# Final layer norm of the last layer: finer hand-off of the output rows between VectorE, ScalarE, GpSimd and the output DMAs

A Trainium2 kernel in raw Bass, reviewed for correctness before it was run.

## The reference

~~~python
import jax, jax.numpy as jnp
from jax import lax
import numpy as np
D_MODEL = 1024
BATCH = 1
SEQ = 512
DEPTH = 2
GRID_W = 64
N_FOURIER_GROUPS = 4
FOURIER_GROUP_DIM = 128
D_FOURIER = N_FOURIER_GROUPS * FOURIER_GROUP_DIM
N_Q_HEADS = 8
N_KV_HEADS = 2
HEAD_DIM = 64
D_ATTN = N_Q_HEADS * HEAD_DIM
D_KV = N_KV_HEADS * HEAD_DIM
ROPE_AXIS_DIM = HEAD_DIM // 2
ROPE_THETA = 10000.0
Q_BLOCK = 128
D_GATE = D_MODEL
SPLITS = [D_FOURIER,
          D_FOURIER + D_ATTN,
          D_FOURIER + D_ATTN + D_KV,
          D_FOURIER + D_ATTN + 2 * D_KV,
          D_FOURIER + D_ATTN + 2 * D_KV + D_GATE]
D_IN_PROJ = D_FOURIER + D_ATTN + 2 * D_KV + 2 * D_GATE
PEER_HEADS = 8
PEER_N_KEYS = 128
PEER_N_EXPERTS = PEER_N_KEYS * PEER_N_KEYS
PEER_TOPK = 16
PEER_QUERY_DIM = 256
PEER_HALF = PEER_QUERY_DIM // 2
PEER_TOKEN_BLOCK = 128
DEEPNORM_ALPHA = (2.0 * DEPTH) ** 0.25
DEEPNORM_BETA = (8.0 * DEPTH) ** -0.25
LN_EPS = 1e-5
RMS_EPS = 1e-6
kernel_name = "hybrid_fnet_gqa_peer_deepnorm_encoder"
def layer_norm(x, g, b):
    xf = x.astype(jnp.float32)
    mu = jnp.mean(xf, axis=-1, keepdims=True)
    xc = xf - mu
    var = jnp.mean(xc * xc, axis=-1, keepdims=True)
    return (xc * lax.rsqrt(var + LN_EPS) * g + b).astype(x.dtype)
def rms_norm(x, g):
    xf = x.astype(jnp.float32)
    ms = jnp.mean(xf * xf, axis=-1, keepdims=True)
    return (xf * lax.rsqrt(ms + RMS_EPS) * g).astype(x.dtype)
def axial_rope_tables(seq_len, dtype):
    rows = seq_len // GRID_W
    row_id = jnp.repeat(jnp.arange(rows, dtype=jnp.float32), GRID_W)
    col_id = jnp.tile(jnp.arange(GRID_W, dtype=jnp.float32), rows)
    inv_freq = 1.0 / (ROPE_THETA ** (jnp.arange(0, ROPE_AXIS_DIM, 2, dtype=jnp.float32) / ROPE_AXIS_DIM))
    ang_r = row_id[:, None] * inv_freq[None, :]
    ang_c = col_id[:, None] * inv_freq[None, :]
    ang = jnp.concatenate([ang_r, ang_r, ang_c, ang_c], axis=-1)
    return jnp.cos(ang).astype(dtype), jnp.sin(ang).astype(dtype)
def apply_axial_rope(x, cos, sin):
    xr = x.reshape(*x.shape[:-1], 2, 2, ROPE_AXIS_DIM // 2)
    rot = jnp.concatenate([-xr[..., 1:2, :], xr[..., 0:1, :]], axis=-2).reshape(x.shape)
    return x * cos[None, :, None, :] + rot * sin[None, :, None, :]
def fourier_mix(xf):
    b, s, _ = xf.shape
    xg = xf.reshape(b, s, N_FOURIER_GROUPS, FOURIER_GROUP_DIM).astype(jnp.float32)
    y = jnp.fft.fft2(xg, axes=(1, 3), norm="ortho").real
    return y.reshape(b, s, D_FOURIER).astype(xf.dtype)
def block_attention(q, k, v):
    b, s = q.shape[:2]
    nblk = s // Q_BLOCK
    grp = N_Q_HEADS // N_KV_HEADS
    qb = q.reshape(b, nblk, Q_BLOCK, N_KV_HEADS, grp, HEAD_DIM).transpose(1, 0, 3, 4, 2, 5)
    kt = k.transpose(0, 2, 1, 3)
    vt = v.transpose(0, 2, 1, 3)
    scale = HEAD_DIM ** -0.5
    def one_block(qblk):
        sc = jnp.einsum('bkgqd,bksd->bkgqs', qblk, kt).astype(jnp.float32) * scale
        p = jax.nn.softmax(sc, axis=-1)
        return jnp.einsum('bkgqs,bksd->bkgqd', p.astype(vt.dtype), vt)
    o = lax.map(one_block, qb)
    return o.transpose(1, 0, 4, 2, 3, 5).reshape(b, s, D_ATTN)
def peer_ffn(x, w_query, sub_keys, u_tab, v_tab):
    b, s, d = x.shape
    xt = x.reshape((b * s) // PEER_TOKEN_BLOCK, PEER_TOKEN_BLOCK, d)
    def one_block(xc):
        q = (xc @ w_query).reshape(-1, PEER_HEADS, 2, PEER_HALF)
        s1 = jnp.einsum('thd,hkd->thk', q[:, :, 0], sub_keys[:, 0]).astype(jnp.float32)
        s2 = jnp.einsum('thd,hkd->thk', q[:, :, 1], sub_keys[:, 1]).astype(jnp.float32)
        v1, i1 = lax.top_k(s1, PEER_TOPK)
        v2, i2 = lax.top_k(s2, PEER_TOPK)
        cand = (v1[..., :, None] + v2[..., None, :]).reshape(*v1.shape[:-1], PEER_TOPK * PEER_TOPK)
        cidx = (i1[..., :, None] * PEER_N_KEYS + i2[..., None, :]).reshape(*i1.shape[:-1], PEER_TOPK * PEER_TOPK)
        sv, pos = lax.top_k(cand, PEER_TOPK)
        eidx = jnp.take_along_axis(cidx, pos, axis=-1)
        gate = jax.nn.softmax(sv, axis=-1)
        u = u_tab[eidx]
        act = jax.nn.gelu(jnp.einsum('thkd,td->thk', u, xc), approximate=False)
        w = gate.astype(act.dtype) * act
        vv = v_tab[eidx]
        return jnp.einsum('thk,thkd->td', w, vv)
    return lax.map(one_block, xt).reshape(b, s, d)
def setup_inputs(seed: int = 0) -> dict:
    key = jax.random.key(seed)
    ks = jax.random.split(key, 20)
    nrm = jax.random.normal
    f32 = jnp.float32
    x = nrm(ks[0], (BATCH, SEQ, D_MODEL), f32)
    ln0_g = 1.0 + 0.02 * nrm(ks[1], (D_MODEL,), f32)
    ln0_b = 0.02 * nrm(ks[2], (D_MODEL,), f32)
    w_in = nrm(ks[3], (DEPTH, D_MODEL, D_IN_PROJ), f32) * D_MODEL ** -0.5
    b_gate = 0.01 * nrm(ks[4], (DEPTH, 2, D_MODEL), f32)
    q_norm_g = 1.0 + 0.02 * nrm(ks[5], (DEPTH, HEAD_DIM), f32)
    k_norm_g = 1.0 + 0.02 * nrm(ks[6], (DEPTH, HEAD_DIM), f32)
    w_branch_fourier = nrm(ks[7], (DEPTH, D_FOURIER, D_MODEL), f32) * D_FOURIER ** -0.5
    w_branch_attn = nrm(ks[8], (DEPTH, D_ATTN, D_MODEL), f32) * D_ATTN ** -0.5
    w_out = nrm(ks[9], (DEPTH, D_MODEL, D_MODEL), f32) * (DEEPNORM_BETA * D_MODEL ** -0.5)
    ln1_g = 1.0 + 0.02 * nrm(ks[10], (DEPTH, D_MODEL), f32)
    ln1_b = 0.02 * nrm(ks[11], (DEPTH, D_MODEL), f32)
    peer_w_query = nrm(ks[12], (DEPTH, D_MODEL, PEER_HEADS * PEER_QUERY_DIM), f32) * D_MODEL ** -0.5
    peer_sub_keys = nrm(ks[13], (DEPTH, PEER_HEADS, 2, PEER_N_KEYS, PEER_HALF), f32) * PEER_HALF ** -0.5
    peer_u = nrm(ks[14], (DEPTH, PEER_N_EXPERTS, D_MODEL), f32) * D_MODEL ** -0.5
    peer_v = nrm(ks[15], (DEPTH, PEER_N_EXPERTS, D_MODEL), f32) * (DEEPNORM_BETA * PEER_HEADS ** -0.5)
    ln2_g = 1.0 + 0.02 * nrm(ks[16], (DEPTH, D_MODEL), f32)
    ln2_b = 0.02 * nrm(ks[17], (DEPTH, D_MODEL), f32)
    return {"x": x, "ln0_g": ln0_g, "ln0_b": ln0_b, "w_in": w_in, "b_gate": b_gate,
            "q_norm_g": q_norm_g, "k_norm_g": k_norm_g,
            "w_branch_fourier": w_branch_fourier, "w_branch_attn": w_branch_attn,
            "w_out": w_out, "ln1_g": ln1_g, "ln1_b": ln1_b,
            "peer_w_query": peer_w_query, "peer_sub_keys": peer_sub_keys,
            "peer_u": peer_u, "peer_v": peer_v, "ln2_g": ln2_g, "ln2_b": ln2_b}
def reference(x, ln0_g, ln0_b, w_in, b_gate, q_norm_g, k_norm_g, w_branch_fourier,
              w_branch_attn, w_out, ln1_g, ln1_b, peer_w_query, peer_sub_keys,
              peer_u, peer_v, ln2_g, ln2_b):
    b, s, _ = x.shape
    x = layer_norm(x, ln0_g, ln0_b)
    cos, sin = axial_rope_tables(s, x.dtype)
    for l in range(DEPTH):
        h = x @ w_in[l]
        xf, q, k, v, g_f, g_a = jnp.split(h, SPLITS, axis=-1)
        y_f = fourier_mix(xf) @ w_branch_fourier[l]
        q = apply_axial_rope(rms_norm(q.reshape(b, s, N_Q_HEADS, HEAD_DIM), q_norm_g[l]), cos, sin)
        k = apply_axial_rope(rms_norm(k.reshape(b, s, N_KV_HEADS, HEAD_DIM), k_norm_g[l]), cos, sin)
        v = v.reshape(b, s, N_KV_HEADS, HEAD_DIM)
        y_a = block_attention(q, k, v) @ w_branch_attn[l]
        mixed = jax.nn.sigmoid(g_f + b_gate[l, 0]) * y_f + jax.nn.sigmoid(g_a + b_gate[l, 1]) * y_a
        x = layer_norm(DEEPNORM_ALPHA * x + mixed @ w_out[l], ln1_g[l], ln1_b[l])
        y_p = peer_ffn(x, peer_w_query[l], peer_sub_keys[l], peer_u[l], peer_v[l])
        x = layer_norm(DEEPNORM_ALPHA * x + y_p, ln2_g[l], ln2_b[l])
    return x
_drawn_inputs = setup_inputs
def setup_inputs(seed=0):
    import zlib
    import numpy as np
    out = dict(_drawn_inputs(seed))
    spreads = {}
    factors = {'b_gate': 8.0, 'q_norm_g': 8.0, 'k_norm_g': 8.0}
    for name, (base, spread) in spreads.items():
        noise = np.random.default_rng([zlib.crc32(name.encode()), seed]).standard_normal(out[name].shape)
        drawn = base * np.exp(spread * noise) if base else spread * noise
        out[name] = __import__('jax').numpy.asarray(drawn.astype(out[name].dtype))
    for name, factor in factors.items():
        out[name] = (out[name] * factor).astype(out[name].dtype)
    return out
~~~

## The kernel before

This version passed the check below.

Parts that the change does not touch are left out, as marked.

~~~python
from contextlib import ExitStack
import concourse.bass as bass
from concourse import mybir
F32 = mybir.dt.float32
F32R = mybir.dt.float32r
F16 = mybir.dt.float16
U32 = mybir.dt.uint32
ALU = mybir.AluOpType
ACT = mybir.ActivationFunctionType
AX_X = mybir.AxisListType.X
P = 128
S, D, DEPTH = 512, 1024, 2
TB, KD = S // P, D // P
GROUPS = 4
HEADS, KV_HEADS, HD = 8, 2, 64
PAIRS = HEADS // KV_HEADS
NORMED = HEADS + KV_HEADS
QKV = (HEADS + 2 * KV_HEADS) * HD
RH, KEYS, TOPK = 8, 128, 16
ALPHA = (2.0 * DEPTH) ** 0.25
LN_EPS, RMS_EPS = 1e-5, 1e-6
SCALE = float(HD) ** -0.5
LOWEST = -3.0e38
GATE_SCALE = 2.0 ** 15
LEVELS = [TOPK * n for n in range(5)]
PIECE = 2048
LANDINGS, SPLITS = 2, 2
CG = 4
HOTS = 4
NG = KEYS // CG
P_Q, P_XF, P_KV, P_DFT = 0, 2, 4, 5
P_GF, P_WF, P_GA, P_WA, P_OUT = 6, 10, 12, 16, 18
P_QUERY, P_TAB = 22, 30
NP = P_TAB + 4 * NG
EG = 14
E_BEFORE = 12
E_WITHIN = 2 * EG - E_BEFORE
KEYS_BESIDE = [0, 2]
E_EXP = 6
A_FIRST, A_PIECES = P_TAB + 4, E_BEFORE - 2 + E_WITHIN
assert A_FIRST % 2 == 0 and A_PIECES % 2 == 0
W_FIRST = 4
assert E_WITHIN == 2 * (S // 64)
BLOCK_ORDER = [(0, 0), (1, 0), (0, 1), (1, 1), (2, 0), (3, 0), (2, 1), (3, 1)]
P_VA = P_TAB + 2 * EG
P_UV = P_VA + 2 * (EG - 1)
V_LAST = NP - 2
assert P_UV + 4 * (NG - EG) == V_LAST and EG % 2 == 0 and NP % 2 == 0
SG = NG - EG - 1
S_UP = P_TAB + 2 * EG
S_FIRST = S_UP + 2
S_DOWN = S_FIRST + 2 * SG
S_LAST = S_DOWN + 2 * EG
NS = S_LAST + 2
assert SG % 2 == 1 and NS == NP - 2 * SG and A_FIRST + A_PIECES == S_FIRST
P1, P2, P3, P5, P4, P7, P6 = range(7)
SEVEN = [P1, P2, P3, P5, P4, P7, P6]
UNIT_SLOT = [2, 3, 0, 1, 0, 1, 2]
UNIT_BLOCK = [(0, 0), (1, 0), (1, 1), (0, 0), (1, 0), (0, 1), (1, 1)]
A11, A12, A22 = range(3)
S1, S2, S3, S4 = range(4)
UNIT_RAW = {P1: A11, P2: A12, P4: A22}
UNIT_SUM = {P3: S4, P5: S1, P7: S3, P6: S2}
HALF = S // 2
NCOS = HALF + 2
T_MID, T_SIN = 2 * NCOS, 3 * NCOS
C_IDENT, C_IOTA, C_DFT, C_COS, C_SIN = 0, 128, 256, 512, 768
N_CONST = 1024
# ... lines 69 to 85 left out
def build(nc, x, stream, keys, ln0, ln1, ln2, qk_gain, gate_bias, consts, out):
    ctx = ExitStack()
    with ctx:
        def sb(name, shape, dt=F32):
            return ctx.enter_context(nc.sbuf_tensor(name, shape, dt))
        def sem(name):
            return ctx.enter_context(nc.semaphore(name))
        def tally(name, pre, per):
            return Tally(sem(name), pre, per)
        X = sb("X", [P, TB, D])
# ... lines 96 to 100 left out
        C = sb("C", [P, N_CONST])
        LNP = sb("LNP", [P, 2, D])
        QKG = sb("QKG", [P, 2, HD])
        GB = sb("GB", [P, 2, KD])
# ... lines 105 to 149 left out
        PT = [overlay(f"PT{i}", kib, [P, TB, S]) for i, kib in enumerate((58, 66, 24))]
# ... lines 151 to 197 left out
        bank = [ctx.enter_context(nc.psum_tensor(f"bank{i}", [P, S], F32)) for i in range(8)]
        early_acts = nc.dram_tensor("early_acts", [EG * CG, P, S], F32, kind="Internal").ap()
        dense = nc.dram_tensor("dense_gates", [NG, P, S, CG], F32, kind="Internal").ap()
# ... lines 201 to 288 left out
        t_added = tally("t_added", 0, 4 * SG)
        s_added = tally("s_added", 0, 6 * SG)
        s_high = tally("s_high", 0, 6 * SG)
        s_bank = tally("s_bank", 0, 2 * SG)
        s_low = tally("s_low", 0, 2 * SG)
        seven_done = tally("seven_done", 1, 7 * SG)
        seven_added = tally("seven_added", 7, 7 * SG)
        scaled = tally("scaled", 0, TB)
        gate_tail = tally("gate_tail", 0, 2)
        acc_zero = tally("acc_zero", 0, 1)
        acc_step = tally("acc_step", 0, 6)
        first_halves = tally("first_halves", 0, 3)
        y_resid = tally("y_resid", 0, 2 * TB)
        x_centred = sem("x_centred")
        x_scaled = sem("x_scaled")
        x_out = sem("x_out")
        out_done = sem("out_done")
        dve_step = sem("dve_step")
        went_on = sem("went_on")
        FILL = [("gf", m) for m in range(KD)] + [("wf", m) for m in range(KD)] + [("ga", m) for m in range(KD)]
        FILL_LEN = {"gf": KD, "wf": GROUPS, "ga": KD}
        FILL_DFT, FILL_Q, FILL_QK, FILL_FIRST, FILL_LAST, FILL_TURNED, FILL_VALUES = 10, 12, 4, 4, 4, 3, 4
        FILL_HALF = 4
        FILL_END = [sum(FILL_LEN[k] for k, _ in FILL[:i + 1]) for i in range(len(FILL))]
        beside = FILL_END[-1] - FILL_DFT - FILL_Q - FILL_QK - FILL_FIRST - FILL_LAST - FILL_TURNED - FILL_VALUES
        FILL_STEP = [FILL_FIRST] + [beside * (u + 1) // 30 - beside * u // 30 for u in range(30)] + [FILL_LAST]
        FILL_UNIT = [-3 if e <= FILL_DFT else -2 if e <= FILL_DFT + FILL_Q else -1 if e <= FILL_DFT + FILL_Q + FILL_QK else
                     min(sum(FILL_DFT + FILL_Q + FILL_QK + sum(FILL_STEP[:u + 1]) < e for u in range(32)), 31) for e in FILL_END]
        FILL_PER = {"gf": 2, "wf": 4, "ga": 2}
        fill_done = tally("fill_done", 0, sum(m % FILL_PER[k] != FILL_PER[k] - 1 for k, m in FILL))
        def filled(layer, i):
# ... lines 320 to 323 left out
        Y_UNITS = [0, 1, 2, 3]
        def by_block(tbs):
            return [(tb, h) for tb in tbs for h in range(2)]
        def by_half(tbs):
            return [(tb, h) for h in range(2) for tb in tbs]
        def stacked(i):
# ... lines 330 to 348 left out
        TURN_LOW, TURN_HIGH = [0, 1, 2, 3], [4, 5, 6, 7]
        TURN_WITHIN = {(1, 1): 2, (0, 2): 3}
        XF_BANK = [4, 5, 6, 7]
        CHAN_BANK = [6, 2, 3, 4, 5]
        COS_BANK, SIN_BANK = [7, 6, 2, 4], [0, 1, 3, 5]
        @block.sync
        def _(sp):
            flat = stream.rearrange("l n p w -> (l n) p w")
            for s in range(LANDINGS):
                for tb in (2 * s, 2 * s + 1):
                    sp.dma_start(X[:, tb, :], x[tb * P:(tb + 1) * P]).then_inc(x_in[tb], 16)
                if s == 0:
                    sp.dma_start(LNP[:], ln0.partition_broadcast(P)).then_inc(ln_in.sem, 16)
                sp.dma_start(landing[s][:], flat[s]).then_inc(landed[s], 16)
                if s == 0:
                    sp.dma_start(C[:], consts).then_inc(const_in, 16)
            def rounds(first, end, ahead):
                with sp.Fori(first, end) as r:
                    for s in range(LANDINGS):
                        sp.wait_ge(split.sem, r * (2 * LANDINGS) + 2 * (s - LANDINGS + 1 + ahead))
                        sp.dma_start(landing[s][:], flat[r * LANDINGS + s]).then_inc(landed[s], 16)
            def wide_rows(l, n):
                quarters = flat[l * NP + P_OUT + 2 * n:l * NP + P_OUT + 2 * n + 2]
                for s in range(LANDINGS):
                    sp.wait_ge(split.sem, split.at(l, 2 * (P_OUT + 2 * n + s - LANDINGS + 1)))
                    sp.dma_start(landing[s][:].rearrange("p (c w) -> p c w", c=2),
                                 quarters[:, :, s * PIECE // 2:(s + 1) * PIECE // 2].rearrange("c p w -> p c w")
                                 ).then_inc(landed[s], 16)
            def seven_pieces(l):
                def up_piece(k, s):
                    n = S_FIRST + 2 * k + s
                    sp.wait_ge(split.sem, split.at(l, 2 * (n - LANDINGS + 1)))
                    sp.dma_start(landing[s][:], flat[4 * k + (l * NP + P_UV + 4 + 2 * s)]).then_inc(landed[s], 16)
                def down_piece(k, s):
                    sp.dma_start(vraw[s][:].rearrange("p c w -> p (c w)"),
                                 flat[4 * k + (l * NP + P_UV + 5 + 2 * s)]).then_inc(v_landed[s].sem, 16)
                def plain_piece(n, s, piece):
                    sp.wait_ge(split.sem, split.at(l, 2 * (n + s - LANDINGS + 1)))
                    sp.dma_start(landing[s][:], flat[l * NP + piece]).then_inc(landed[s], 16)
                for s in range(2):
                    plain_piece(S_UP, s, P_UV + 2 * s)
                for s in range(2):
                    up_piece(0, s)
                for s in range(2):
                    sp.wait_ge(spilled[s].sem, spilled[s].at(l, 16 * (S // 64)))
                sp.wait_ge(gate_tail.sem, gate_tail.at(l, 2))
                for s in range(2):
                    down_piece(0, s)
                with sp.Fori(0, SG - 1) as k:
                    up_piece(k + 1, 0)
                    up_piece(k + 1, 1)
                    sp.wait_ge(v_low.sem, v_low.at(l, 7 * k + (P4 + 1)))
                    down_piece(k + 1, 0)
                    sp.wait_ge(v_low.sem, v_low.at(l, 7 * k + 7))
                    down_piece(k + 1, 1)
                for s in range(2):
                    plain_piece(S_DOWN, s, V_LAST + s)
                for s in range(2):
                    plain_piece(S_DOWN + 2, s, P_UV + 1 + 2 * s)
            begin = 1
            for l in range(DEPTH):
                fewer = l * (NS - NP)
                rounds(begin, (l * NP + P_OUT) // LANDINGS, fewer)
                for n in range(2):
                    wide_rows(l, n)
                rounds((l * NP + P_OUT + 4) // LANDINGS, (l * NP + P_VA) // LANDINGS, fewer)
                seven_pieces(l)
                rounds((l * NP + P_VA) // LANDINGS, (l * NP + P_UV) // LANDINGS, fewer + (S_DOWN + 4 - P_VA))
                begin = (l + 1) * NP // LANDINGS
            for tb in range(TB):
                if tb < TB - 1:
                    sp.wait_ge(x_out, tb + 1)
                else:
                    sp.wait_ge(x_normed.sem, x_normed.at(DEPTH - 1, TB + 1))
                sp.dma_start(out[tb * P:(tb + 1) * P], X[:, tb, :]).then_inc(out_done, 16)
            sp.wait_ge(out_done, 16 * TB)
        @block.gpsimd
        def _(pool):
            def in_two(x, h):
                return x[:, h * PIECE // 2:(h + 1) * PIECE // 2]
            def by_chunks(x, h):
                return x[:].rearrange("p (c h w) -> p h c w", c=2, h=2)[:, h]
            def low_half(s, h, halves=in_two):
                nc.gpsimd.tensor_tensor(halves(part_l[s], h), halves(landing[s], h), halves(part_h[s], h).bitcast(F32),
                                        ALU.subtract).then_inc(split.sem, 1)
            def split_round(l, r, skipped, halves=in_two, sevens=None):
                for s in range(LANDINGS):
                    pool.wait_ge(landed[s], l * (8 * NS) + (r * 16 + 16))
                    pool.wait_ge(used.sem, used.at(l, r * LANDINGS + (s - SPLITS + 1)))
                    pool.sem_inc(went_on, 1)
                    for h in range(2):
                        if sevens is not None:
                            pool.wait_ge(seven_done.sem, seven_done.at(l, sevens[s][h]))
                        nc.gpsimd.tensor_scalar(halves(part_h[s], h), halves(landing[s], h), 1.0, 0.0, ALU.mult,
                                                ALU.add).then_inc(high_part.sem, 1)
                        pool.wait_ge(high_part.sem, high_part.at(l, r * (2 * LANDINGS) + (2 * (s - skipped) + h + 1)))
                        low_half(s, h, halves)
            def first_round():
                pool.wait_ge(x_normed.sem, 2)
                for s in range(LANDINGS):
                    pool.wait_ge(landed[s], 16)
                    pool.sem_inc(went_on, 1)
                    for h in range(2):
                        pool.wait_ge(high_part.sem, 2 * s + h + 1)
                        low_half(s, h)
            def low_round(l, r):
                for s in range(LANDINGS):
                    pool.sem_inc(went_on, 1)
                    for h in range(2):
                        pool.wait_ge(high_within.sem, high_within.at(l, r * (2 * LANDINGS) + (2 * s + h + 1 - 2 * A_FIRST)))
                        low_half(s, h)
            def seven_lows(l, k):
                def up_lows(s):
                    for h in range(2):
                        pool.wait_ge(u_high.sem, u_high.at(l, 4 * k + (2 * s + h + 1)))
                        low_half(s, h)
                def down_low(i):
                    pool.wait_ge(v_high.sem, v_high.at(l, 7 * k + (i + 1)))
                    nc.gpsimd.tensor_tensor(unit(part_l, i), block_of(*UNIT_BLOCK[i]), unit(part_h, i).bitcast(F32),
                                            ALU.subtract).then_inc(v_low.sem, 1)
                def table_sum(n, lows, out, left, right):
                    pool.wait_ge(v_low.sem, v_low.at(l, 7 * k + lows))
                    if n > 1:
                        pool.wait_ge(t_added.sem, t_added.at(l, 4 * k + n - 1))
                    nc.gpsimd.tensor_tensor(block_of(*out), block_of(*left), block_of(*right),
                                            ALU.subtract).then_inc(t_added.sem, 1)
                b11, b12, b21, b22 = (0, 0), (0, 1), (1, 0), (1, 1)
                pool.sem_inc(went_on, 1)
                up_lows(0)
                down_low(P1)
                down_low(P2)
                pool.wait_ge(v_landed[1].sem, v_landed[1].at(l, 16 * k + 16))
                table_sum(1, P1 + 1, b11, b12, b11)
                table_sum(2, P1 + 1, b12, b22, b12)
# ... lines 483 to 489 left out
            def pieces_of(l):
# ... lines 491 to 494 left out
                for s in range(LANDINGS):
                    for h in range(2):
                        pool.sem_inc(went_on, 1)
                        pool.wait_ge(high_part.sem, high_part.at(l, 2 * (P_QUERY + s) + h + 1))
                        low_half(s, h)
                with pool.Fori(P_QUERY // LANDINGS + 1, A_FIRST // LANDINGS) as r:
                    split_round(l, r, 0)
                with pool.Fori(A_FIRST // LANDINGS, (A_FIRST + A_PIECES) // LANDINGS) as r:
                    low_round(l, r)
                with pool.Fori(0, SG) as k:
                    seven_lows(l, k)
                split_round(l, S_DOWN // LANDINGS, A_PIECES + 2 * SG, in_two,
                            [[7 * SG - 7 + (P4 + 1), 7 * SG - 7 + (P7 + 1)], [7 * SG, 7 * SG]])
                with pool.Fori(S_DOWN // LANDINGS + 1, NS // LANDINGS) as r:
                    split_round(l, r, A_PIECES + 2 * SG)
            first_round()
            pieces_of(0)
            with pool.Fori(1, DEPTH) as l:
                split_round(l, 0, 0)
                pieces_of(l)
            for tb in range(TB - 1):
                pool.wait_ge(x_scaled, tb + 1)
                nc.gpsimd.tensor_tensor(X[:, tb, :], X[:, tb, :], LNP[:, 1, :], ALU.add).then_inc(x_out, 1)
        @block.scalar
        def _(act):
            def root(count, cols):
                act.wait_ge(root_in.sem, count)
                nc.scalar.activation(rs[:, 1, cols], rs[:, 0, cols], ACT.Sqrt).then_inc(root_out.sem, 1)
            def xt_parts(tbs, banks, at, order=by_block):
                for i, (tb, h) in enumerate(order(tbs)):
                    act.wait_ge(xt_bank.sem, at(i + 1))
                    nc.scalar.copy(XTh[:, 4 * h:4 * h + 4, tb * P:(tb + 1) * P],
                                   bank[banks[i]][:].rearrange("p (k t) -> p k t", k=4)).then_inc(xt_high.sem, 1)
            for k in range(2):
                act.sem_inc(spilled[k].sem, 16)
            def first_highs(s):
                act.wait_ge(landed[s], 16)
                for h in range(2):
                    w = slice(h * PIECE // 2, (h + 1) * PIECE // 2)
                    nc.scalar.copy(part_h[s][:, w], landing[s][:, w]).then_inc(high_part.sem, 1)
            root(1, slice(0, 2))
            first_highs(0)
            xt_parts([0, 1], TURN_LOW, lambda n: n)
            first_highs(1)
            root(2, slice(2, 4))
            with act.Fori(0, DEPTH) as l:
                xt_parts([2, 3], TURN_HIGH, lambda n: xt_bank.at(l, n))
                act.wait_ge(x_normed.sem, x_normed.at(l, 0))
                act.dma_start(LNP[:], ln1[l].partition_broadcast(P)).then_inc(ln_in.sem, 16)
                act.dma_start(QKG[:], qk_gain[l].partition_broadcast(P)).then_inc(par_in.sem, 16)
                act.dma_start(GB[:], gate_bias[l]).then_inc(par_in.sem, 16)
# ... lines 546 to 580 left out
                def stack_copy(i):
                    act.wait_ge(qk_turned.sem, qk_turned.at(l, i + 1))
                    dst = stacked(i)
                    nc.scalar.copy(dst, bank[i % 6][0:dst.shape[0], :]).then_inc(qk_copied.sem, 1)
                act.wait_ge(par_in.sem, par_in.at(l, 32))
                act.wait_ge(y_summed.sem, y_summed.at(l, GROUPS))
# ... lines 587 to 611 left out
                for u in range(32):
# ... lines 613 to 615 left out
                    nc.scalar.activation(prob[:, u % 2, :], bank[u % 2][:], ACT.Exp, bias=att[:, 1, u:u + 1],
                                         scale=SCALE, accum_out=att[:, 2, u:u + 1]).then_inc(exped.sem, 1)
                    if u >= 1:
                        fill_gates(u - 1)
# ... lines 620 to 644 left out
                xt_parts([2, 3], [4, 5, 6, 7], lambda n: xt_bank.at(l, 2 * TB + n))
                act.wait_ge(x_normed.sem, x_normed.at(l, TB))
                act.dma_start(LNP[:], ln2[l].partition_broadcast(P)).then_inc(ln_in.sem, 16)
                def ks_copy(h):
                    act.wait_ge(key_scored.sem, key_scored.at(l, h + 1))
# ... lines 650 to 737 left out
                for slot in range(4):
                    act.wait_ge(early_saved[slot].sem, early_saved[slot].at(l, 16 * EG))
                def scale_rows(tbs):
                    for tb in tbs:
                        nc.scalar.activation(X[:, tb, :], X[:, tb, :], ACT.Copy, scale=ALPHA).then_inc(scaled.sem, 1)
                def fetch(g, par, acts_too):
                    act.dma_start(gate[par][:], dense[g]).then_inc(gate_in[par].sem, 16)
# ... lines 745 to 783 left out
                def seven_group(k, par, last):
                    def multiplied(n):
                        return seven_done.sem, seven_done.at(l, 7 * k + n)
                    def added(n):
                        return t_added.sem, t_added.at(l, 4 * k + n)
                    next_par, ups = 1 - par, 2 * k + S_FIRST
# ... lines 790 to 792 left out
                    activate(k + 1, 1, ups + 1)
                    act.wait_ge(*added(1))
                    down_high(P5)
                    if last:
# ... lines 797 to 802 left out
                    act.wait_ge(*multiplied(P3 + 1))
                    act.wait_ge(*added(4))
                    down_high(P4)
                    act.wait_ge(*multiplied(P5 + 1))
                    act.wait_ge(*added(2))
                    down_high(P7)
                    activate(k + 1, 2, None)
                    act.wait_ge(*added(3))
                    down_high(P6)
                    activate(k + 1, 3, ups + 2)
# ... lines 813 to 840 left out
                    for par in range(2):
                        seven_group(2 * m + par, par, False)
                seven_group(SG - 1, 0, True)
                act.wait_ge(seven_done.sem, seven_done.at(l, 7 * SG))
                fetch(0, 1, True)
                down_highs(0, 0, (v_low.sem, v_low.at(l, 7 * SG)), 1)
                down_highs(1, 1, (used.sem, used.at(l, S_DOWN + 2)), 2)
                with act.Fori(1, EG // 2 - 1) as m:
                    for par in range(2):
                        down_highs(2 * m + par, par, (used.sem, used.at(l, 4 * m + (S_DOWN + 2 * par))), 2 * m + (par + 1))
                for par in range(2):
                    down_highs(EG - 2 + par, par, (used.sem, used.at(l, S_DOWN + 2 * (EG - 2 + par))), None)
                root(root_in.at(l, 5), slice(0, 2))
                with act.If_lt(act.to_reg(l), DEPTH - 1):
                    xt_parts([0, 1], TURN_LOW, lambda n: xt_bank.at(l, 3 * TB + n))
                root(root_in.at(l, 6), slice(2, 4))
            for tb in range(TB - 1):
                act.wait_ge(x_centred, tb + 1)
                nc.scalar.activation(X[:, tb, :], X[:, tb, :], ACT.Copy, scale=rs[:, 3, tb:tb + 1]).then_inc(x_scaled, 1)
        @block.vector
        def _(dve):
            dve.sem_inc(seven_added.sem, 7)
            def inv_root(ch, n_out, cols):
                v, r0 = rs[:, 2, cols], rs[:, 1, cols]
                a, r = rs[:, 0, cols], rs[:, 3, cols]
                nc.vector.reciprocal(a, v).then_inc(root_in.sem, 1)
                dve.wait_ge(root_out.sem, n_out)
                ch.link(nc.vector.scalar_tensor_tensor(out=a, in0=v, scalar=-0.5, in1=r0, op0=ALU.mult, op1=ALU.mult))
                ch.link(nc.vector.tensor_tensor(a, a, r0, ALU.mult))
                ch.link(nc.vector.scalar_tensor_tensor(out=r, in0=a, scalar=1.5, in1=r0, op0=ALU.add, op1=ALU.mult))
            def half_stats(ch, tb, h, rows=None):
                ch.mark(nc.vector.bn_stats(stats[:, tb, h, :], X[:, tb, h * S:(h + 1) * S] if rows is None else rows))
            def norm_root(ch, pair, n_root, n_par):
                ch.wait()
                cols = slice(2 * pair, 2 * pair + 2)
                for tb in (2 * pair, 2 * pair + 1):
                    ch.mark(nc.vector.bn_aggr(mv[:, tb, :], stats[:, tb, :, :].rearrange("p a b -> p (a b)")))
                ch.wait()
                ch.link(nc.vector.tensor_scalar(rs[:, 2, cols], mv[:, cols, 1], LN_EPS, None, ALU.add))
                inv_root(ch, n_root, cols)
                dve.wait_ge(ln_in.sem, n_par)
                dve.sem_inc(went_on, 1)
            def centred(ch, tb, to_x):
                halves = [(bank[2 * tb + h][:], slice(h * S, (h + 1) * S)) for h in range(2)]
                for rows, w in halves:
                    ch.mark(nc.vector.scalar_tensor_tensor(out=X[:, tb, w] if to_x else rows, in0=rows,
                                                           scalar=mv[:, tb, 0:1], in1=LNP[:, 0, w],
                                                           op0=ALU.subtract, op1=ALU.mult))
                ch.wait()
                return halves
            def normed_banks(ch, tbs):
                for tb in tbs:
                    for rows, w in centred(ch, tb, False):
                        ins = nc.vector.scalar_tensor_tensor(out=X[:, tb, w], in0=rows, scalar=rs[:, 3, tb:tb + 1],
                                                             in1=LNP[:, 1, w], op0=ALU.mult, op1=ALU.add)
                    ins.then_inc(x_normed.sem, 1)
            def centred_rows(ch, tbs):
                for tb in tbs:
                    centred(ch, tb, True)
                    dve.sem_inc(x_centred, 1)
            def layer_norm(ch, pair, n_root, n_par):
                norm_root(ch, pair, n_root, n_par)
                for tb in (2 * pair, 2 * pair + 1):
                    xb = X[:, tb, :]
                    ch.link(nc.vector.scalar_tensor_tensor(out=xb, in0=xb, scalar=mv[:, tb, 0:1], in1=LNP[:, 0, :],
                                                           op0=ALU.subtract, op1=ALU.mult))
                    nc.vector.scalar_tensor_tensor(out=xb, in0=xb, scalar=rs[:, 3, tb:tb + 1], in1=LNP[:, 1, :],
                                                   op0=ALU.mult, op1=ALU.add).then_inc(x_normed.sem, 1)
            def low_parts(tbs, banks, at, order=by_block):
                for i, (tb, h) in enumerate(order(tbs)):
                    dve.wait_ge(xt_high.sem, at(i + 1))
                    part = XTh[:, 4 * h:4 * h + 4, tb * P:(tb + 1) * P].bitcast(F32)
                    nc.vector.tensor_tensor(XTl[:, 4 * h:4 * h + 4, tb * P:(tb + 1) * P],
                                            bank[banks[i]][:].rearrange("p (k t) -> p k t", k=4),
                                            part, ALU.subtract).then_inc(xt_low.sem, 1)
            pre = Chain(dve, dve_step, 0)
            for pair in range(2):
# ... lines 918 to 927 left out
            with dve.Fori(0, DEPTH) as l:
# ... lines 929 to 969 left out
                def rope_sum(a, b, turn, done):
                    ch.wait()
                    nc.vector.tensor_tensor(qkv[:, :, a * HD:b * HD], turn[:, 0], turn[:, 1],
                                            ALU.add).then_inc(done.sem, 1)
                dve.wait_ge(par_in.sem, par_in.at(l, 32))
                gained(0)
# ... lines 976 to 984 left out
                nc.vector.tensor_tensor(mid_l[0:1].rearrange("p g c -> p (g c)"), bank[CHAN_BANK[0]][0:1, :],
                                        mid_h[0:1].rearrange("p g c -> p (g c)").bitcast(F32),
                                        ALU.subtract).then_inc(chan_low.sem, 1)
                for g in range(GROUPS):
                    dve.wait_ge(chan_high.sem, chan_high.at(l, g + 2))
                    nc.vector.tensor_tensor(Zl[:, g, :, :].rearrange("p a c -> p (a c)"), bank[CHAN_BANK[g + 1]][:],
                                            Zh[:, g, :, :].rearrange("p a c -> p (a c)").bitcast(F32),
                                            ALU.subtract).then_inc(chan_low.sem, 1)
                rope_sum(0, HEADS, q_turn, q_roped)
                for g in range(GROUPS):
                    if g == GROUPS // 2:
                        for h in range(2):
                            dve.wait_ge(q_high.sem, q_high.at(l, h + 1))
                            nc.vector.tensor_tensor(q_split[:, 2 * h:2 * h + 2, :, 1, :],
                                                    qkv[:, 2 * h:2 * h + 2, 0:S].rearrange("p t (h d) -> p t h d", d=HD),
                                                    q_split[:, 2 * h:2 * h + 2, :, 0, :].bitcast(F32),
                                                    ALU.subtract).then_inc(q_low.sem, 1)
                    dve.wait_ge(*y_ready(l, g))
                    dve.wait_ge(sines_copied.sem, sines_copied.at(l, g + 1))
# ... lines 1004 to 1020 left out
                def row_max(u):
                    dve.wait_ge(scored.sem, scored.at(l, u + 1))
                    ch.link(nc.vector.tensor_reduce(att[:, 0, u:u + 1], bank[u % 2][:], AX_X, ALU.max))
                    nc.vector.tensor_scalar(att[:, 1, u:u + 1], att[:, 0, u:u + 1], -SCALE, None,
                                            ALU.mult).then_inc(max_ready.sem, 1)
                def o_rest(j):
                    dve.wait_ge(o_high.sem, o_high.at(l, j + 1))
# ... lines 1028 to 1243 left out
                def sums(a, par, p):
# ... lines 1245 to 1247 left out
                    dve.wait_ge(w_full.sem, w_full.at(l, CG * a + (2 * p + 2)))
                    nc.vector.tensor_tensor(s_of(S1), s_of(S1), w1[:, HALF:S], ALU.add).then_inc(s_added.sem, 1)
                    dve.wait_ge(s_added.sem, s_added.at(l, 6 * a + (3 * p + 1)))
                    nc.vector.tensor_tensor(s_of(S2), s_of(S1), w0[:, 0:HALF], ALU.subtract).then_inc(s_added.sem, 1)
                    dve.wait_ge(s_added.sem, s_added.at(l, 6 * a + (3 * p + 2)))
                    nc.vector.tensor_tensor(s_of(S4), w1[:, 0:HALF], s_of(S2), ALU.subtract).then_inc(s_added.sem, 1)
                def raw_lows(a, par, p):
                    dve.wait_ge(s_high.sem, s_high.at(l, 6 * a + (3 * p + 1)))
# ... lines 1256 to 1258 left out
                    nc.vector.tensor_tensor(raw_l[par][:, A12:A22 + 1, p, :], halves_of(bank[2 * p + 1][:]),
                                            raw_h[par][:, A12:A22 + 1, p, :].bitcast(F32),
                                            ALU.subtract).then_inc(s_bank.sem, 1)
                def sum_lows(a, par, p):
                    dve.wait_ge(s_high.sem, s_high.at(l, 6 * a + (3 * p + 3)))
                    nc.vector.tensor_tensor(sum_l[par][:, :, p, :], sum_of[par][:, :, p, :],
                                            sum_h[par][:, :, p, :].bitcast(F32), ALU.subtract).then_inc(s_low.sem, 1)
                def end_lows(half):
                    for c in (2 * half, 2 * half + 1):
                        dve.wait_ge(w_high.sem, w_high.at(l, c + 1))
                        nc.vector.tensor_tensor(end_l[:, c, :], bank[c][:], end_h[:, c, :].bitcast(F32),
                                                ALU.subtract).then_inc(w_low.sem, 1)
                x11, x12, x21, x22 = (X[:, 2 * t:2 * t + 2, h * S:(h + 1) * S] for t in range(2) for h in range(2))
                INTO = {P1: [x11, acc], P2: [x11], P3: [x12], P5: [x12, x22], P4: [x21], P7: [x21, x22], P6: [acc]}
# ... lines 1273 to 1317 left out
                def gather_seven(group, half, step):
                    dst, j = [(x12, 0), (x21, 0), (x12, 1), (x21, 1), (x22, 0), (x22, 1)][2 * step + half]
                    dve.wait_ge(seven_added.sem, seven_added.at(l, 7 * SG))
                    dve.wait_ge(y_added.sem, y_added.at(l, 4 * group + (2 * half + 1)))
                    nc.vector.tensor_tensor(dst[:, j, :], dst[:, j, :], acc[:, j, :], ALU.add).then_inc(acc_step.sem, 1)
                    dve.wait_ge(acc_step.sem, acc_step.at(l, 2 * step + (half + 1)))
                for p in range(2):
# ... lines 1325 to 1344 left out
                def last_half(tb, h):
# ... lines 1346 to 1351 left out
                    rows = bank[2 * tb + h][:]
                    nc.vector.tensor_tensor(rows, X[:, tb, h * S:(h + 1) * S], rows, ALU.add).then_inc(y_resid.sem, 1)
                def last_stats(tb, h, n):
                    dve.wait_ge(y_resid.sem, y_resid.at(l, n))
                    half_stats(ch, tb, h, bank[2 * tb + h][:])
                for h in range(2):
                    for tb in range(2):
                        last_half(tb, h)
                        last_stats(tb, h, 2 * h + tb + 1)
                norm_root(ch, 0, root_out.at(l, 5), ln_in.at(l, 32))
                steps = ch.n
                with dve.If_lt(dve.to_reg(l), DEPTH - 1):
                    normed_banks(ch, (0, 1))
                ch.n = steps
                with dve.If_eq(dve.to_reg(l), DEPTH - 1):
                    centred_rows(ch, (0, 1))
                for tb in (2, 3):
                    last_half(tb, 0)
                    last_stats(tb, 0, tb + 3)
                for tb in (2, 3):
                    with dve.If_lt(dve.to_reg(l), DEPTH - 1):
                        low_parts([tb - 2], TURN_LOW[2 * tb - 4:2 * tb - 2], lambda n: xt_high.at(l, 3 * TB + 2 * tb - 4 + n))
                    last_half(tb, 1)
                    last_stats(tb, 1, tb + 5)
                norm_root(ch, 1, root_out.at(l, 6), ln_in.at(l, 32))
                steps = ch.n
                with dve.If_lt(dve.to_reg(l), DEPTH - 1):
                    normed_banks(ch, (2, 3))
                    low_parts([2, 3], TURN_HIGH, lambda n: xt_high.at(l, 4 * TB + n))
                ch.n = steps
                with dve.If_eq(dve.to_reg(l), DEPTH - 1):
                    centred_rows(ch, (2,))
                    normed_banks(ch, (3,))
        @block.tensor
        def _(pe):
            def product(dst, sth, stl, mvh, mvl, first, last):
                nc.tensor.matmul(dst, sth, mvh, start=first, stop=False)
                nc.tensor.matmul(dst, sth, mvl, start=False, stop=False)
                return nc.tensor.matmul(dst, stl, mvh, start=False, stop=last)
            def turn_x(tbs, banks, normed, low=None, order=by_block):
                for i, (tb, h) in enumerate(order(tbs)):
                    if h == 0:
                        pe.wait_ge(x_normed.sem, normed(tb + 1))
                    if low is not None:
                        pe.wait_ge(xt_low.sem, low(i))
                    for k in range(4):
                        c = 4 * h + k
                        ins = nc.tensor.transpose(bank[banks[i]][:, k * P:(k + 1) * P],
# ... lines 1400 to 1404 left out
            with pe.Fori(0, DEPTH) as l:
# ... lines 1406 to 1471 left out
                def scores(u):
# ... lines 1473 to 1477 left out
                    nc.tensor.matmul(bank[u % 2][:], q, k_low[g][:], start=False,
                                     stop=True).then_inc(scored.sem, 1)
                def turn_probs(u):
                    pe.wait_ge(prob_ready.sem, prob_ready.at(l, u + 1))
# ... lines 1482 to 1784 left out
def shape_tables():
# ... lines 1786 to 1797 left out
    sign = np.tile(np.repeat([-1.0, 1.0], HD // 4), 2)
# ... lines 1799 to 1812 left out
def kernel(x, ln0_g, ln0_b, w_in, b_gate, q_norm_g, k_norm_g, w_branch_fourier, w_branch_attn, w_out,
# ... lines 1814 to 1819 left out
    DF = GROUPS * P
# ... lines 1821 to 1858 left out
    args = [nc.dram_tensor(n, a.shape, F32, kind="ExternalInput").ap() for n, a in arrays.items()]
    out = nc.dram_tensor("out", (S, D), F32, kind="ExternalOutput").ap()
# ... lines 1861 to 1866 left out
~~~

## The change

The change shortens the tail after the last layer's second layer norm. ScalarE now scales row blocks 0 and 1 inside the last trip, as soon as VectorE has centred them, instead of after its loop. Block 2 passes through ScalarE and GpSimd in two halves, and block 3 is finished on VectorE and stored as two half-row DMAs from two queues. Centring instructions signal `x_centred` directly on completion, so VectorE no longer stops to wait for its own writes before signalling.

~~~diff
--- before.py
+++ after.py
@@ -300,8 +300,9 @@
         first_halves = tally("first_halves", 0, 3)
         y_resid = tally("y_resid", 0, 2 * TB)
         x_centred = sem("x_centred")
         x_scaled = sem("x_scaled")
+        x_last = sem("x_last")
         x_out = sem("x_out")
         out_done = sem("out_done")
         dve_step = sem("dve_step")
         went_on = sem("went_on")
@@ -414,15 +415,15 @@
                 rounds((l * NP + P_OUT + 4) // LANDINGS, (l * NP + P_VA) // LANDINGS, fewer)
                 seven_pieces(l)
                 rounds((l * NP + P_VA) // LANDINGS, (l * NP + P_UV) // LANDINGS, fewer + (S_DOWN + 4 - P_VA))
                 begin = (l + 1) * NP // LANDINGS
-            for tb in range(TB):
-                if tb < TB - 1:
-                    sp.wait_ge(x_out, tb + 1)
-                else:
-                    sp.wait_ge(x_normed.sem, x_normed.at(DEPTH - 1, TB + 1))
+            for tb, added in enumerate((1, 2, 4)):
+                sp.wait_ge(x_out, added)
                 sp.dma_start(out[tb * P:(tb + 1) * P], X[:, tb, :]).then_inc(out_done, 16)
-            sp.wait_ge(out_done, 16 * TB)
+            sp.wait_ge(x_last, 1)
+            sp.dma_start(out[3 * P:4 * P, 0:S], X[:, 3, 0:S]).then_inc(out_done, 16)
+            sp.wait_ge(out_done, 16 * (TB + 1))
+        TAIL_ROWS = [(0, slice(0, D)), (1, slice(0, D)), (2, slice(0, S)), (2, slice(S, D))]
         @block.gpsimd
         def _(pool):
             def in_two(x, h):
                 return x[:, h * PIECE // 2:(h + 1) * PIECE // 2]
@@ -511,11 +512,11 @@
             pieces_of(0)
             with pool.Fori(1, DEPTH) as l:
                 split_round(l, 0, 0)
                 pieces_of(l)
-            for tb in range(TB - 1):
-                pool.wait_ge(x_scaled, tb + 1)
-                nc.gpsimd.tensor_tensor(X[:, tb, :], X[:, tb, :], LNP[:, 1, :], ALU.add).then_inc(x_out, 1)
+            for n, (tb, w) in enumerate(TAIL_ROWS):
+                pool.wait_ge(x_scaled, n + 1)
+                nc.gpsimd.tensor_tensor(X[:, tb, w], X[:, tb, w], LNP[:, 1, w], ALU.add).then_inc(x_out, 1)
         @block.scalar
         def _(act):
             def root(count, cols):
                 act.wait_ge(root_in.sem, count)
@@ -526,8 +527,11 @@
                     nc.scalar.copy(XTh[:, 4 * h:4 * h + 4, tb * P:(tb + 1) * P],
                                    bank[banks[i]][:].rearrange("p (k t) -> p k t", k=4)).then_inc(xt_high.sem, 1)
             for k in range(2):
                 act.sem_inc(spilled[k].sem, 16)
+            def scaled_rows(tb, w, n_centred):
+                act.wait_ge(x_centred, n_centred)
+                nc.scalar.activation(X[:, tb, w], X[:, tb, w], ACT.Copy, scale=rs[:, 3, tb:tb + 1]).then_inc(x_scaled, 1)
             def first_highs(s):
                 act.wait_ge(landed[s], 16)
                 for h in range(2):
                     w = slice(h * PIECE // 2, (h + 1) * PIECE // 2)
@@ -852,12 +856,16 @@
                     down_highs(EG - 2 + par, par, (used.sem, used.at(l, S_DOWN + 2 * (EG - 2 + par))), None)
                 root(root_in.at(l, 5), slice(0, 2))
                 with act.If_lt(act.to_reg(l), DEPTH - 1):
                     xt_parts([0, 1], TURN_LOW, lambda n: xt_bank.at(l, 3 * TB + n))
+                with act.If_eq(act.to_reg(l), DEPTH - 1):
+                    for tb in range(2):
+                        scaled_rows(tb, slice(0, D), 2 * tb + 2)
                 root(root_in.at(l, 6), slice(2, 4))
-            for tb in range(TB - 1):
-                act.wait_ge(x_centred, tb + 1)
-                nc.scalar.activation(X[:, tb, :], X[:, tb, :], ACT.Copy, scale=rs[:, 3, tb:tb + 1]).then_inc(x_scaled, 1)
+            for h in range(2):
+                scaled_rows(2, slice(h * S, (h + 1) * S), 4 + h + 1)
+            act.wait_ge(x_last, 2)
+            act.dma_start(out[3 * P:4 * P, S:D], X[:, 3, S:D]).then_inc(out_done, 16)
         @block.vector
         def _(dve):
             dve.sem_inc(seven_added.sem, 7)
             def inv_root(ch, n_out, cols):
@@ -879,26 +887,34 @@
                 ch.link(nc.vector.tensor_scalar(rs[:, 2, cols], mv[:, cols, 1], LN_EPS, None, ALU.add))
                 inv_root(ch, n_root, cols)
                 dve.wait_ge(ln_in.sem, n_par)
                 dve.sem_inc(went_on, 1)
-            def centred(ch, tb, to_x):
-                halves = [(bank[2 * tb + h][:], slice(h * S, (h + 1) * S)) for h in range(2)]
-                for rows, w in halves:
-                    ch.mark(nc.vector.scalar_tensor_tensor(out=X[:, tb, w] if to_x else rows, in0=rows,
-                                                           scalar=mv[:, tb, 0:1], in1=LNP[:, 0, w],
-                                                           op0=ALU.subtract, op1=ALU.mult))
-                ch.wait()
-                return halves
+            def banks_of(tb):
+                return [(bank[2 * tb + h][:], slice(h * S, (h + 1) * S)) for h in range(2)]
+            def centre(dst, rows, tb, w):
+                return nc.vector.scalar_tensor_tensor(out=dst, in0=rows, scalar=mv[:, tb, 0:1], in1=LNP[:, 0, w],
+                                                      op0=ALU.subtract, op1=ALU.mult)
+            def scale_and_shift(rows, tb, w):
+                return nc.vector.scalar_tensor_tensor(out=X[:, tb, w], in0=rows, scalar=rs[:, 3, tb:tb + 1],
+                                                      in1=LNP[:, 1, w], op0=ALU.mult, op1=ALU.add)
             def normed_banks(ch, tbs):
                 for tb in tbs:
-                    for rows, w in centred(ch, tb, False):
-                        ins = nc.vector.scalar_tensor_tensor(out=X[:, tb, w], in0=rows, scalar=rs[:, 3, tb:tb + 1],
-                                                             in1=LNP[:, 1, w], op0=ALU.mult, op1=ALU.add)
+                    for rows, w in banks_of(tb):
+                        ch.mark(centre(rows, rows, tb, w))
+                    ch.wait()
+                    for rows, w in banks_of(tb):
+                        ins = scale_and_shift(rows, tb, w)
                     ins.then_inc(x_normed.sem, 1)
-            def centred_rows(ch, tbs):
+            def centred_rows(tbs):
                 for tb in tbs:
-                    centred(ch, tb, True)
-                    dve.sem_inc(x_centred, 1)
+                    for rows, w in banks_of(tb):
+                        centre(X[:, tb, w], rows, tb, w).then_inc(x_centred, 1)
+            def last_rows(ch, tb):
+                for rows, w in banks_of(tb):
+                    ch.mark(centre(rows, rows, tb, w))
+                ch.wait()
+                for rows, w in banks_of(tb):
+                    scale_and_shift(rows, tb, w).then_inc(x_last, 1)
             def layer_norm(ch, pair, n_root, n_par):
                 norm_root(ch, pair, n_root, n_par)
                 for tb in (2 * pair, 2 * pair + 1):
                     xb = X[:, tb, :]
@@ -1363,9 +1379,9 @@
                 with dve.If_lt(dve.to_reg(l), DEPTH - 1):
                     normed_banks(ch, (0, 1))
                 ch.n = steps
                 with dve.If_eq(dve.to_reg(l), DEPTH - 1):
-                    centred_rows(ch, (0, 1))
+                    centred_rows((0, 1))
                 for tb in (2, 3):
                     last_half(tb, 0)
                     last_stats(tb, 0, tb + 3)
                 for tb in (2, 3):
@@ -1379,10 +1395,10 @@
                     normed_banks(ch, (2, 3))
                     low_parts([2, 3], TURN_HIGH, lambda n: xt_high.at(l, 4 * TB + n))
                 ch.n = steps
                 with dve.If_eq(dve.to_reg(l), DEPTH - 1):
-                    centred_rows(ch, (2,))
-                    normed_banks(ch, (3,))
+                    centred_rows((2,))
+                    last_rows(ch, 3)
         @block.tensor
         def _(pe):
             def product(dst, sth, stl, mvh, mvl, first, last):
                 nc.tensor.matmul(dst, sth, mvh, start=first, stop=False)
~~~

## The check

The check is the build for the chip, then a run in the instruction-level simulator with its race detector on. The run must end, and the outputs must be finite and agree with the reference within bounds. The ways it can end:

A. it passes
B. a data race: two accesses to the same memory (SBUF, PSUM or DRAM) that nothing orders, a PSUM bank conflict among them
C. a semaphore race: a wait that different increments can meet, or an increment or clear that is not ordered with a wait and can change what the wait sees
D. deadlock or hang: instructions wait on each other for ever, whether the build finds the cycle, the simulator stops, or the run times out
E. NaN or inf turns up in an output or on the way
F. wrong values: finite, but they differ from the reference by more than the check allows
G. a read of memory that was never written or still holds another tile's data, or an access out of bounds
H. the build refuses the kernel: no space, an operand or instruction that the hardware rules do not allow, or a check of the builder such as low-precision accumulation
I. the chip stops the program with an error

## The review, before the run

**New counters.** `x_centred` now rises once per half: 4 for blocks 0 and 1, 2 for block 2. ScalarE waits for 2, 4, 5 and 6, which matches. `x_scaled` gets 4 increments against GpSimd's waits for 1 to 4 over `TAIL_ROWS`. `x_out` gets 4, and SP waits for 1, 2 and 4. `x_last` gets 2, with SP waiting for 1 and ScalarE for 2. `out_done` gets 3 + 1 + 1 DMAs, which is 80 = `16 * (TB + 1)`. All are safe.

**Deadlock.** ScalarE's new `If_eq` block sits between root 5 and root 6. VectorE issues `centred_rows((0, 1))` before it needs root 6, and nothing there waits for ScalarE. There is no cycle.

**X, rs, mv, LNP in the tail.** `rs[:, 3, 0:2]` is complete before centring, through the last `ch.link` of `inv_root`. Pair 1 writes only columns 2:4 of `rs` and `mv`. Block 0 and 1 rows of X are not touched again by VectorE in the last trip. LNP is not reloaded after the last ln2. The two block 3 DMAs write disjoint columns of `out`. Safe.

**x_normed.** The last trip no longer increments it for block 3. SP's removed wait is its only visible consumer there. Safe.

**The VectorE chain `dve_step`.** This deserves the least trust. Class `Chain` is not shown, but its use (`mark`, `wait`, `link`, `steps = ch.n`, `ch.n = steps`) fits a running build-time count that is compared with the semaphore. The two branches of each If are built one after the other, with the count rewound between them. Later code therefore uses the count left by the second branch, so both branches must raise the semaphore by the same amount wherever a later wait uses that count.

Before the change they did. For the first pair, `normed_banks(ch, (0, 1))` marks 4 and `centred_rows(ch, (0, 1))` marked 4. For the second pair it was 4 against 2 + 2.

Now `centred_rows((0, 1))` marks nothing. Let s be `steps` after `norm_root(ch, 0, ...)`. In trip l = 0 the `If_lt` branch runs and the semaphore really reaches s+4. The code built after the Ifs continues from `ch.n = s`.

- Four `last_stats` calls for blocks 2 and 3 mark up to s+4 by count, while the semaphore really goes to s+8.
- `norm_root(ch, 1, ...)` opens with `ch.wait()` for s+4, which was met before any of those four `bn_stats` ran.
- `bn_aggr` for block 3 then reads `stats[:, 3]` with nothing ordering it after the `bn_stats` of (3, 1). The earlier three are covered indirectly by the later `y_resid` waits.
- After the two `bn_aggr` marks the wait is for s+6. Three finished `bn_stats` already give s+7, so `tensor_scalar` reads `mv[:, 2:4, 1]` unordered with `bn_aggr`.
- The `link` waits in `inv_root` and the `ch.wait()` in `normed_banks(ch, (2, 3))` lag by the same four.

Program order on VectorE does not close this. The Trainium skill's "VectorE: DVE Perf Modes" says the drain between operations does not make a same-engine read after write safe, and that a semaphore is needed. The kernel agrees by waiting on its own `y_resid` before `half_stats`.

The last trip is consistent: it takes the zero-mark branch and its count equals the semaphore. Layer 0's true total is unchanged at 4 + 4, so a fixed per-layer base would still hold. The waits are met too early, never too late, so the symptom is unordered access and not a hang. In-order simulated values might even be right, but the race detector should report `stats`, `mv` or `rs`.

**Remaining doubt.** A `Chain` that resets itself at each wait would make the imbalance harmless, but then saving and restoring `ch.n` would serve no purpose.

Chances: A 10, B 79, C 4, D 2, E 1, F 2, G 0, H 2, I 0.

Forecast: B.

## The result

The version failed with a data race.

~~~text
RaceCondition: Single-core race (core 0)
READ(stats) without proper synchronization with prior op WRITE(stats) which is DVE instruction #2084, but this READ is only synchronized with DVE instructions through #2083.
Prior Instruction I-6370 : DVE BNStats wait:S[y_resid]>=R[DVE_tmp_3530] out=[dt.float32@stats_set+42:[[48, 128], [1, 6]]] in=[dt.float32@bank7_set:[[512, 128], [1, 512]]]  update:S[dve_step]++1
Current Instruction I-6373 : DVE BNStatsAggregate out=[dt.float32@mv_set+6:[[8, 128], [1, 2]]] in=[dt.float32@stats_set+36:[[48, 128], [1, 12]]]  update:S[dve_step]++1
~~~

## The repair

A later version passed the same check. Against the failing version:

~~~diff
--- before.py
+++ after.py
@@ -1372,21 +1372,21 @@
                     half_stats(ch, tb, h, bank[2 * tb + h][:])
                 for h in range(2):
                     for tb in range(2):
                         last_half(tb, h)
                         last_stats(tb, h, 2 * h + tb + 1)
                 norm_root(ch, 0, root_out.at(l, 5), ln_in.at(l, 32))
                 steps = ch.n
                 with dve.If_lt(dve.to_reg(l), DEPTH - 1):
                     normed_banks(ch, (0, 1))
-                ch.n = steps
                 with dve.If_eq(dve.to_reg(l), DEPTH - 1):
                     centred_rows((0, 1))
+                    dve.sem_inc(dve_step, ch.n - steps)
                 for tb in (2, 3):
                     last_half(tb, 0)
                     last_stats(tb, 0, tb + 3)
                 for tb in (2, 3):
                     with dve.If_lt(dve.to_reg(l), DEPTH - 1):
                         low_parts([tb - 2], TURN_LOW[2 * tb - 4:2 * tb - 2], lambda n: xt_high.at(l, 3 * TB + 2 * tb - 4 + n))
                     last_half(tb, 1)
                     last_stats(tb, 1, tb + 5)
                 norm_root(ch, 1, root_out.at(l, 6), ln_in.at(l, 32))
~~~

## Why

**The fault.** The two branches of the first pair's If no longer raise `dve_step` equally often, while the build-time count is still rewound between them. The body of `Chain` is not shown. Its use fits a running count `ch.n` that `mark` and `link` raise and that `wait` compares with `dve_step`, and the tool's message fits that reading.

Let s be the count saved by `steps = ch.n` after `norm_root(ch, 0, ...)`.

- `normed_banks(ch, (0, 1))` marks 4, two halves for each of two blocks. `ch.n = steps` then sets the count back to s.
- The old `centred_rows(ch, (0, 1))` marked 4 as well, so the code built afterwards continued from s+4 whichever branch ran.
- The new `centred_rows((0, 1))` increments `x_centred` and marks nothing. The code built afterwards continues from s.

In the last trip only the `If_eq` branch runs, and s is right. In trip l = 0 the `If_lt` branch runs, and the semaphore stands four above the count:

1. The semaphore reaches s+4 before blocks 2 and 3 are begun.
2. The four `last_stats` calls, in the order (2,0), (3,0), (2,1), (3,1), bring the count to s+4 but the semaphore to s+8.
3. `norm_root(ch, 1, ...)` opens with `ch.wait()` for s+4, which is already met and so orders none of the four.
4. The `y_resid` wait in `last_stats` still covers all VectorE work up to the add that feeds the last `bn_stats`. It does not cover that `bn_stats` itself.

The message names that pair. The write is `stats_set+42`, which is 3·12 + 6, block 3 half 1, read from `bank7_set`. The reader is the `bn_aggr` writing `mv_set+6`, block 3. "Through #2083" against "#2084" is the gap of one instruction that step 4 leaves. The message does not name the trip; the arithmetic puts it at l = 0.

**The repair.** Removing the first `ch.n = steps` lets the count go on from s+4, which is true in trip 0. `dve.sem_inc(dve_step, ch.n - steps)` adds the same 4 in the last trip, where no instruction would. The opening wait of `norm_root(ch, 1, ...)` is then for s+8 on both paths and needs all four `bn_stats`.

This cures the race. The four increments stand for no work, but they cannot cover unfinished work either: the links of `inv_root` have brought the semaphore to s before them. The centring they replace signals its readers through `x_centred`. Both changed lines are needed. Removing the rewind alone would leave the last trip four short at a wait, which would hang (not run).

The second `ch.n = steps` stays. There `normed_banks(ch, (2, 3))` marks 4 and the new branch only 2, through `last_rows(ch, 3)`. No chain wait follows `last_rows(ch, 3)` in the printed part of the trip, and the repaired version passed.

**Not settled.** How the chain's base is set for each trip is not shown. The message reports one race; the later waits that also lag by four do not appear in it.

## On a chip

It could do harm. The skill's VectorE page says the drain does not make a same-engine read after write safe, measured with a per-partition statistic read stale by the very next operation, so layer 0 could normalise blocks 2 and 3 with stale numbers. In the reported pair the `bn_aggr` of block 2 stands between, and the page measured one intervening operation to be enough; by the counts the `tensor_scalar` that reads `mv` right after the last `bn_aggr` is the more exposed, though that page did not measure `bn_aggr` and nothing here was run on a chip.

## The review in hindsight

The review was right in the letter and in the place. The deciding step was counting marks in each branch: "Now `centred_rows((0, 1))` marks nothing", set against the 4 of `normed_banks`, with the count rewound between. It then found which accesses escape. It said the first three `bn_stats` are covered by the `y_resid` waits and that the one of (3, 1) is not, which is the pair in the message.

One small gap is real. Having stated that both branches must raise the semaphore by the same amount wherever a later wait uses the count, the review counted the second pair only as it was before, "4 against 2 + 2", and did not say that it is now 4 against 2. It closed the point with "a fixed per-layer base would still hold", which no printed line proves. The repaired version keeps that inequality and passes, so the forecast does not suffer.

## What to carry to other kernels

Where a build-time count follows a semaphore through runtime branches and later waits use that count, every branch must raise the semaphore by what the count assumes; recount each branch whenever a marked instruction gets another semaphore. Take the trip that goes through the other branch and write the real value beside the expected one. A semaphore that runs ahead of the count does not hang a greater-or-equal wait: the wait is met early and can leave the latest accesses unordered, and on VectorE program order does not stand in for it.
